# A change to a kernel

A Trainium2 kernel in raw Bass. Each change is traced through the code before it is run; then its result is given, and at the end why.

## The inputs

From the reference program:

~~~python
D_MODEL = 1024
BATCH = 1
SEQ = 256
DEPTH = 2
GRID_W = 64
CTX_LEN = 256
HEAD_DIM = 64
D_CONV = 512
CONV_K = 31
NA_HEADS = 8
NA_MAX_ROWS = 8
NA_COLS = 16
WA_HEADS = 8
WA_KV_HEADS = 2
WA_WINDOW = 128
WA_BLOCK = 128
ROPE_BASE = 10000.0
EPS = 1e-6
D_NA = NA_HEADS * HEAD_DIM
D_WA = WA_HEADS * HEAD_DIM
D_WA_KV = WA_KV_HEADS * HEAD_DIM
SPLIT_SIZES = (2 * D_CONV, D_CONV, D_NA, D_NA, D_NA, D_NA, D_WA, D_WA_KV, D_WA_KV, D_WA, 3 * D_MODEL)
D_IN = sum(SPLIT_SIZES)
SPLIT_POINTS = tuple(int(v) for v in np.cumsum(SPLIT_SIZES)[:-1])
SPLIT_STARTS = (0,) + SPLIT_POINTS
NSA_HEADS = 8
NSA_GROUPS = 2
CMP_BLOCK = 32
CMP_STRIDE = 16
CMP_HIDDEN = 256
SEL_BLOCK = 64
SEL_TOPK = 8
NSA_WINDOW = 512
SWA_HEADS = 8
SWA_GROUPS = 2
SWA_WINDOW = 128
FOX_HEADS = 8
FOX_GATE_BIAS = 3.0
Q_BLOCK = 128
REL_BUCKETS = 32
REL_MAX_DIST = 128
D_FF = 2816
N_BRANCH = 3
LN_EPS = 1e-5
DN_ALPHA = (2 * DEPTH) ** 0.25
DN_BETA = (8 * DEPTH) ** -0.25
W_A = NSA_HEADS * HEAD_DIM
def setup_inputs(seed=0):
    out = dict(first_inputs(seed))
    for name, value in second_inputs(seed + 1).items():
        if name != "x":
            out[name + "_2"] = value
    return out
def setup_inputs(seed=0):
    import zlib
    import numpy as np
    out = dict(_drawn_inputs(seed))
    spreads = {}
    factors = {'ctx': 3.548,
     'norm_g': 8.0,
     'b_ada': 5.718,
     'conv_b': 8.0,
     'cln_g': 8.0,
     'cln_b': 8.0,
     'na_q_norm': 8.0,
     'na_k_norm': 8.0,
     'na_rpb': 8.0,
     'wa_q_norm': 8.0,
     'wa_k_norm': 8.0,
     'wa_sink': 8.0,
     'cmp_pe_k_2': 8.0,
     'cmp_pe_v_2': 7.578,
     'cmp_k_w1_2': 3.358,
     'cmp_k_w2_2': 3.446,
     'swa_sinks_2': 8.0,
     'fox_b_f_2': 64.0,
     'b_gate_2': 64.0}
    for name, (base, spread) in spreads.items():
        noise = np.random.default_rng([zlib.crc32(name.encode()), seed]).standard_normal(out[name].shape)
        drawn = base * np.exp(spread * noise) if base else spread * noise
        out[name] = jnp.asarray(drawn.astype(out[name].dtype))
    for name, factor in factors.items():
        out[name] = (out[name] * factor).astype(out[name].dtype)
    return out
~~~

## The kernel

This version passes the check below. Parts that the changes do not touch are left out, as marked.

~~~python
from contextlib import ExitStack
import numpy as np
import concourse.bass as bass
from concourse import mybir
F32 = mybir.dt.float32
F32R = mybir.dt.float32r
ALU = mybir.AluOpType
ACT = mybir.ActivationFunctionType
AX = mybir.AxisListType
P = 128
D = 1024
KT = D // P
S = 256
DEPTH = 2
DH = 64
# ... lines 16 to 25 left out
NC_CMP = 15
# ... lines 27 to 34 left out
KCMP, VCMP, KSLC, VSLC, KWIN, VWIN = (512 + 128 * i for i in range(6))
GA = 1280
QB, KB, VB = 1304, 1816, 1944
QC, KC, VC, FC = 2072, 2584, 3096, 3608
ADA_CHUNKS = 12
GLU_CHUNKS = 4
QKV_CHUNKS = 10
GATE_CHUNKS = 2
MERGE_CHUNKS = 6
# ... lines 44 to 50 stand in the diff
CHUNKS = DEPTH * (CHUNKS1 + CHUNKS2)
def _columns(sizes):
    at, out = 0, {}
    for name, n in sizes:
        out[name] = (at, at + n)
        at += n
    return out, at
CONSTS, N_CONST = _columns([
    ("ident", 128), ("ones_model", 128), ("ones_conv", 128), ("head_mean", 128),
    ("rotate", 128), ("upto", 2 * 256), ("cos", 256), ("sin", 256), ("band", 2 * 256), ("zeros", 256),
    ("causal", 256), ("causal_band", 256), ("cmp_mask", 2 * NC_CMP), ("na_mask", 64),
    ("flip", 128), ("fold", 2 * NC_CMP), ("flip_rows", 128), ("bucket", 511)])
N_RESIDENT = CONSTS["bucket"][0]
RUN = 5 * 31 + GRID_W
# ... lines 65 to 74 left out
        self.sem, self.n = sem, 0
def build(nc, wstream, xT, ctxT, cT, consts, vecs, rpb, rel, out):
    ctx = ExitStack()
    with ctx:
        names = {}
        def sb(name, shape, dt=F32, stack=ctx, side="left"):
            names[name] = names.get(name, 0) + 1
            if names[name] > 1:
                name = f"{name}_{names[name]}"
            return stack.enter_context(nc.sbuf_tensor(name, shape, dt, side=side))
        def count(name):
            return Count(ctx.enter_context(nc.semaphore(name)))
# ... lines 87 to 97 left out
        psum = ctx.enter_context(nc.psum_tensor("psum", [P, 4096], F32))
        def const(name, rows=P):
            a, b = CONSTS[name]
            return cst[0:rows, a:b]
        def par(layer, name):
            a, b = VECS[name]
            return vec[:, layer, a:b]
# ... lines 105 to 107 left out
        chunk_done = count("chunk_done")
        acc_free = count("acc_free")
        loaded = count("loaded")
        step = count("step")
        read = count("read")
        mixed = count("mixed")
        gpart = count("gpart")
        hpart = count("hpart")
        lpart = count("lpart")
# ... lines 117 to 124 left out
        upper = count("upper")
        lower = count("lower")
        added = count("added")
        parted = count("parted")
        normed = count("normed")
        rotated = count("rotated")
        sined = count("sined")
# ... lines 132 to 137 stand in the diff
        def load_one(sp, i, s):
            c = g0[0] + s + RING
            sp.wait_ge(split_done.sem, 2 * (c - RING + 1) + 4 * i)
            sp.wait_ge(landed[c % 2].sem, 16 * (c // 2 + i))
            sp.dma_start(ring[:, (c + 2 * i) % RING, :], wstream[c + 2 * i]).then_inc(landed[c % 2].sem, 16)
        def round_next(act, i, s):
            c = g0[0] + s + 1
            act.wait_ge(landed[c % 2].sem, 16 * (c // 2 + i + 1))
            if c > 1 or not isinstance(i, int) or i:
                act.wait_ge(chunk_done.sem, c - 1 + 2 * i)
            for half in range(2):
                round_half(act, c, i, half)
        def round_half(act, c, i, half):
            h = slice(half * HALF, (half + 1) * HALF)
            act.activation(w_hi[:, c % 2, h], ring[:, (c + 2 * i) % RING, h], ACT.Copy).then_inc(hi_done.sem, 1)
        def rest_next(dve, i, s):
            c = g0[0] + s + 1
            for half in range(2):
                rest_half(dve, c, i, half)
        def rest_half(dve, c, i, half):
            h = slice(half * HALF, (half + 1) * HALF)
            dve.wait_ge(hi_done.sem, 2 * c + 1 + half + 4 * i)
            dve.tensor_tensor(w_lo[:, c % 2, h], ring[:, (c + 2 * i) % RING, h],
                              w_hi[:, c % 2, h].bitcast(F32), ALU.subtract).then_inc(split_done.sem, 1)
# ... lines 162 to 179 left out
        def acc(s, n, at=0):
            a = 2048 * ((g0[0] + s) % 2) + at
            return psum[:, a:a + n]
# ... lines 183 to 192 left out
        def pe_columns(pe, i, s, hi, lo, tok, kt=KT, before=None):
# ... lines 194 to 205 left out
        def pe_side_by_side(pe, hi, lo, before, tok=S):
            pe_acc(pe, 0, 0)
            pe_half(pe, 0, 0, 1)
            for k in range(KT):
                before(k)
                for m in range(2):
                    mm = three(pe, acc(0, tok, m * 512), slice((m * KT + k) * P, (m * KT + k + 1) * P), g0[0] % 2,
                               hi(k), lo(k), k == 0, k == KT - 1)
            mm.then_inc(chunk_done.sem, 1)
        def pe_rows(pe, i, s, tok, cols):
# ... lines 216 to 228 left out
        def pe_stacked(pe, i, s, o, both, first, last):
# ... lines 230 to 237 left out
        def model_operand(tok):
            return (lambda k: x_hi[:, k, 0:tok]), (lambda k: x_lo[:, k, 0:tok])
        def used(n):
            g0[0] += n
# ... lines 242 to 244 left out
                def _(sp):
                    for c in range(RING):
                        if c >= 2:
                            sp.wait_ge(landed[c % 2].sem, 16 * (c // 2))
                        sp.dma_start(ring[:, c, :], wstream[c]).then_inc(landed[c % 2].sem, 16)
                @block.scalar
                def _(act):
                    act.dma_start(c_in[:], cT).then_inc(loaded.sem, 16)
                    act.wait_ge(landed[0].sem, 16)
                    for half in range(2):
                        h = slice(half * HALF, (half + 1) * HALF)
                        act.activation(w_hi[:, 0, h], ring[:, 0, h], ACT.Copy).then_inc(hi_done.sem, 1)
                    act.wait_ge(loaded.sem, 16)
                    act.activation(c_in[:], c_in[:], ACT.Silu).then_inc(step.sem, 1)
                @block.vector
                def _(dve):
                    for half in range(2):
                        h = slice(half * HALF, (half + 1) * HALF)
                        dve.wait_ge(hi_done.sem, 1 + half)
                        dve.tensor_tensor(w_lo[:, 0, h], ring[:, 0, h], w_hi[:, 0, h].bitcast(F32),
                                          ALU.subtract).then_inc(split_done.sem, 1)
            step.n, loaded.n = 1, 16
        def mod_stage(mod, rows, layer, scratch, tables):
            b, r0, s0, lb = step.n, rooted.n, scaled_x.n, loaded.n
# ... lines 269 to 271 left out
                def _(sp):
                    if layer == 0:
                        sp.wait_ge(read.sem, read.n + 2)
                        sp.dma_start(table, tables[2][:]).then_inc(loaded.sem, 16)
                        sp.wait_ge(loaded.sem, lb + 16)
                @block.tensor
                def _(pe):
                    for t in range(3 * KT):
                        mm = pe.transpose(psum[:, 4 * t:4 * t + 4], rows[:, t * P:t * P + P], const("ident")[0:4, 0:4])
                    mm.then_inc(step.sem, 1)
                    if layer == 0:
                        pe.matmul(psum[0:2 * HEADS, 2048:2048 + 511], tables[0][:], tables[1][:], start=True, stop=True
                                  ).then_inc(read.sem, 1)
                @block.scalar
                def _(act):
                    inverse_root(act, psum[:, 1024:1024 + 2 * S], rs[:], eps_col, r0)
                    if layer == 0:
                        act.wait_ge(read.sem, read.n + 1)
                        act.activation(tables[2][:], psum[0:2 * HEADS, 2048:2048 + 511], ACT.Copy).then_inc(read.sem, 1)
# ... lines 291 to 323 left out
                def _(dve):
                    dve.memset(c_both[:].bitcast(F32), 0.0).then_inc(step.sem, 1)
                    dve.wait_ge(step.sem, b + 1)
                    dve.tensor_copy(c_both[:, :, 0:2], c_in[:]).then_inc(step.sem, 1)
                    dve.wait_ge(step.sem, b + 2)
                    dve.tensor_tensor(c_both[:, :, 2:4], c_in[:], c_both[:, :, 0:2].bitcast(F32), ALU.subtract
                                      ).then_inc(step.sem, 1)
# ... lines 331 to 385 left out
                def _(dve):
                    for j in range(n):
                        rest_next(dve, j // 2, j % 2)
# ... lines 389 to 401 left out
        def model_norm(mod, scales, scratch):
            m0, u0, l0, s0 = mixed.n, upper.n, lower.n, scaled_x.n
# ... lines 404 to 459 left out
            def dve(self, dve, c):
                dve.wait_ge(step.sem, self.b + 1)
                for k in range(KT):
                    dve.tensor_tensor(x[:, k, 0:S], x[:, k, 0:S], self.mean, ALU.subtract).then_inc(centred.sem, 1)
                if self.more:
                    rest_half(dve, c, 0, 0)
        def layer_norm(layer, which):
            gains, biases = par(layer, f"ln{which}_g"), par(layer, f"ln{which}_b")
            r0, s0, u0, l0 = rooted.n, scaled_x.n, upper.n, lower.n
            c = g0[0] + 1
            def src(k):
# ... lines 471 to 508 left out
        class Attention:
# ... lines 510 to 575 left out
                        pe.wait_ge(taken.sem, self.at(taken, u["pair"] - 2))
# ... lines 577 to 583 left out
            def dve(self, dve, t):
# ... lines 585 to 628 left out
                if v in self.ends and self.halves:
                    pair = self.steps[v]["pair"]
# ... lines 631 to 634 left out
                elif v in self.ends:
                    pair = self.steps[v]["pair"]
# ... lines 637 to 671 left out
        def attention_buffers(st, keys, turned_at=None, side="left"):
# ... lines 673 to 706 left out
                def _(sp):
                    if layer == 0:
                        sp.dma_start(x[:, :, 0:S], xT).then_inc(stored.sem, 16)
                        sp.dma_start(x[:, :, S:2 * S], ctxT).then_inc(stored.sem, 16)
                    load_ahead(sp, n)
# ... lines 712 to 872 left out
            def _(dve):
                dve.memset(eps_col, EPS)
                dve.memset(ln_eps_col, LN_EPS)
        start_stage(c_in)
        def block1(layer):
            tok = 2 * S if layer == 0 else S
            sets = tok // S
            with ExitStack() as st:
# ... lines 881 to 883 left out
                with ExitStack() as st5:
# ... lines 885 to 888 left out
                    with ExitStack() as st2:
                        rows = sb("rows", [4, 3 * D], stack=st2)
# ... lines 891 to 931 left out
        def glu_stage(layer, cpad, glu_gate, tok, norm, na_bias):
            sets = tok // S
            n = GLU_CHUNKS
            lb, f0, p0 = loaded.n, parted.n, hpart.n
            raw = NA_COLS + 256 - HEADS * RUN
            bank = [2048 * ((g0[0] + h // 2) % 2) + 1024 + 512 * (h % 2) for h in range(HEADS)]
            with nc.Block() as block:
                @block.sync
                def _(sp):
                    for a in range(2):
                        off = (layer * HEADS * 15 + 5 - a) * 31 + 15 - (GRID_W - 1)
                        sp.dma_start(na_bias[a * GRID_W:(a + 1) * GRID_W, raw:].rearrange("p (h r) -> p h r", h=HEADS),
                                     bass.AP(rpb.tensor, off, [[1, GRID_W], [15 * 31, HEADS], [1, RUN]])
                                     ).then_inc(loaded.sem, 16)
                    load_ahead(sp, n)
                @block.tensor
                def _(pe):
                    hi, lo = model_operand(tok)
                    for j in range(n):
# ... lines 951 to 954 left out
                        if j % 2 == 0:
                            pe.wait_ge(loaded.sem, lb + 32)
                            for h in range(2 * j, 2 * j + 4):
                                if h >= 4:
                                    pe.wait_ge(hpart.sem, p0 + h - 3)
                                rows = bass.AP(na_bias.tensor, na_bias.offset + raw + h * RUN,
# ... lines 961 to 965 left out
                def _(act):
                    norm.act(act)
                    for j in range(n):
# ... lines 969 to 972 left out
                        if j < 2:
                            wide = acc(j % 2, 1024 if j == 0 else 2 * tok).rearrange("p (m t) -> p m t", m=2)
# ... lines 975 to 983 left out
                def _(pool):
                    pool.memset(cpad[:, :, :, 0:PAD], 0.0)
                    pool.memset(cpad[:, :, :, PAD + S:], 0.0)
                    norm.pool(pool)
# ... lines 988 to 1017 left out
        def qkv_stage(layer, tok, cpad, conv_out, nq, nk, nv, wq, wk, wv, tmp, st):
# ... lines 1019 to 1021 left out
            plan = [(1, 2 * S, nk[:, 0:2, :]), (1, 2 * S, nk[:, 2:4, :]), (3, 2 * S, wk[:, :, :]),
# ... lines 1023 to 1031 left out
            cb, b, r0, w0, n0, t0, s0, f0, c0, d0 = (c.n for c in (
# ... lines 1033 to 1040 left out
            with nc.Block() as block:
                @block.sync
                def _(sp):
                    load_ahead(sp, n)
# ... lines 1045 to 1095 left out
                def _(dve):
# ... lines 1097 to 1102 left out
                    for j in range(n):
# ... lines 1104 to 1112 left out
                        for c in range(cuts[j], cuts[j + 1]):
                            ct, k = taps[c]
                            src = cpad[:, ct, 0:sets, k:k + S]
# ... lines 1116 to 1125 left out
                def _(pool):
                    def norm(e):
# ... lines 1128 to 1193 left out
                    def _(pe):
                        for t in range(a.length):
                            a.pe(pe, t)
                    @block.vector
                    def _(dve):
                        for t in range(a.length):
                            a.dve(dve, t)
                    @block.scalar
                    def _(act):
                        for t in range(a.length):
                            a.act_turned(act, t)
                            a.act_exp(act, t)
        for layer in range(DEPTH):
# ... lines 1207 to 1245 left out
        def ffn_stage(layer, norm, more=True, bias=None):
# ... lines 1247 to 1251 left out
            d0, v0 = tile_done.n, updated.n
# ... lines 1253 to 1255 left out
            with ExitStack() as st:
# ... lines 1257 to 1271 left out
                with nc.Block() as block:
                    @block.sync
                    def _(sp):
                        if bias:
                            bias.sync(sp)
                        each_chunk(sp, min(up + down, CHUNKS + 1 - RING - g0[0]), lambda i, s: load_one(sp, i, s))
# ... lines 1278 to 1338 left out
                    def _(dve):
                        if norm:
                            norm.dve(dve)
                        def chunk(i, s):
                            if not (norm and first(i, s)):
                                rest_next(dve, i, s)
                            dve.wait_ge(read.sem, r0 + s + 1 + 2 * i)
# ... lines 1346 to 1356 left out
                        for n, m in enumerate(order):
                            if n < KT - 1:
                                dve.wait_ge(tile_done.sem, d0 + n + 1)
                            else:
                                dve.wait_ge(chunk_done.sem, g0[0] + up + down)
# ... lines 1362 to 1369 left out
                    def _(pool):
                        def chunk(i, s):
                            j = 2 * i + s
                            pool.wait_ge(acc_free.sem, g0[0] + s + 1 + 2 * i)
                            pool.tensor_copy(h_hi[:, j, :], hid[:, s, :]).then_inc(upper.sem, 1)
                            pool.wait_ge(upper.sem, h0 + s + 1 + 2 * i)
                            pool.tensor_tensor(h_lo[:, j, :], hid[:, s, :], h_hi[:, j, :].bitcast(F32),
                                               ALU.subtract).then_inc(lower.sem, 1)
# ... lines 1378 to 1384 left out
        def mix_stage(layer):
            with ExitStack() as st:
                kv_cmp, prod = x[:, 0:4, S:], x[:, 0:4, S:]
                v_c = x[:, 4:8, S:]
                kkf = (x_hi[:, 0:4, S:], x_lo[:, 0:4, S:])
                qb = (x_hi[:, 4:8, S:], x_lo[:, 4:8, S:])
                qa = [sb("qa", [P, 4, S], F32R, stack=st) for _ in range(2)]
                v_b = sb("v_b", [P, 2, 160], stack=st, side="right")
                def queries(qs):
                    return [("kk", tuple(t[:, m:m + 2, :] for t in qs), DH ** -0.5) for m in (0, 2)]
                def in_place_of(qs):
# ... lines 1396 to 1412 stand in the diff
                    forget = Forget(layer, v_b, fox_bias, st)
                    bufs = attention_buffers(st, S, side="right")
                    near = Attention(nsa_steps(qa, kkc, kks, kkw, v_sw, vc, gates), in_place_of(qa), bufs,
                                     turn_bank=3072, outs=(512, 2560), halves=True)
                    attend_and_project(near, forget, [
                        *queries(qb), ("kk", (kkb[0][:], kkb[1][:]), 1.0), *queries(qc),
                        ("kk", (kkf[0][:, 0:2, :], kkf[1][:, 0:2, :]), 1.0),
                        ("kk", (kkf[0][:, 2:4, :], kkf[1][:, 2:4, :]), 1.0),
                        ("r", v_c[:, 0:4:2, :], 1.0), ("r", v_c[:, 1:4:2, :], 1.0)])
                with ExitStack() as st2:
                    y = sb("y", [P, KT, S], stack=st2)
# ... lines 1424 to 1429 left out
        def woven(steps, halves, extra=()):
            out, done = [], 0
# ... lines 1432 to 1438 left out
        def pe_half_columns(pe, j, half, hi, lo, kt, place, middle, before=None):
# ... lines 1440 to 1503 left out
        def attend_and_project(a, forget, plan):
            n = len(plan)
            u0 = upper.n
            halves = [j for j, (kind, _, _) in enumerate(plan) if kind == "kk"]
            items = woven(a.length, 2 * n, [(e, 2 * e + 1) for e in range(forget.PARTS)])
            def result(j):
                return acc(j, 512).rearrange("p (m t) -> p m t", m=2)
            with nc.Block() as block:
                @block.sync
                def _(sp):
                    load_ahead(sp, n)
# ... lines 1515 to 1532 left out
                def _(act):
                    def take(j):
                        kind, o, scale = plan[j]
# ... lines 1536 to 1548 left out
                def _(dve):
                    def take(j):
                        kind, o, scale = plan[j]
# ... lines 1552 to 1568 left out
        def attend_and_merge(a, branches, y, sg, prod, bias, moments):
# ... lines 1570 to 1576 left out
            u0, l0, a0, p0 = upper.n, lower.n, added.n, parted.n
# ... lines 1578 to 1587 left out
            with nc.Block() as block:
                @block.sync
                def _(sp):
                    load_ahead(sp, n)
# ... lines 1592 to 1651 left out
                def _(dve):
                    def y_lower(part, m):
                        dve.wait_ge(upper.sem, u0 + part + 1)
# ... lines 1655 to 1657 left out
                    def take(j):
                        kind, b, i = seq[j]
                        if kind == "out":
                            xs = x[:, 2 * i:2 * i + 2, 0:S]
                            dve.wait_ge(chunk_done.sem, g0[0] + j + 1)
                            dve.scalar_tensor_tensor(out=xs, in0=xs, scalar=DN_ALPHA,
                                                     in1=acc(j, 2 * S).rearrange("p (m t) -> p m t", m=2),
                                                     op0=ALU.mult, op1=ALU.add).then_inc(acc_free.sem, 1)
# ... lines 1666 to 1668 left out
                        dve.wait_ge(chunk_done.sem, g0[0] + j + 1)
                        for piece in range(2):
# ... lines 1671 to 1674 left out
                            dve.scalar_tensor_tensor(
                                out=prod[:, m, :] if b else dest, in0=sg[:, m, :], scalar=1.0,
                                in1=projected(j, piece).rearrange("p (m t) -> p m t", m=2), op0=ALU.add,
                                op1=ALU.mult).then_inc((parted, acc_free)[piece].sem, 1)
                        for piece in range(2 if b else 0):
# ... lines 1680 to 1685 left out
                            dve.tensor_tensor(dest, dest, prod[:, m, :], ALU.add).then_inc(added.sem, 1)
# ... lines 1687 to 1701 left out
                    for m in range(2):
                        xs = x[:, KT - 2 + m, 0:S]
                        dve.wait_ge(*((tile_done.sem, tile_done.n + 1), (chunk_done.sem, g0[0] + n))[m])
                        dve.scalar_tensor_tensor(out=xs, in0=xs, scalar=DN_ALPHA, in1=acc(n - 1, S, 512 * m),
                                                 op0=ALU.mult, op1=ALU.add).then_inc((updated, acc_free)[m].sem, 1)
                    moments.dve(dve, g0[0] + n + 1)
            parted.n += 6
            added.n += 8
            upper.n += 3
            lower.n += 3
            gpart.n += 12
# ... lines 1713 to 1843 stand in the diff
                            mm = pe.matmul(psum[:, at:at + W], rows[:, w, t * P:t * P + P], const("fold", DH),
                                           start=True, stop=True)
                    mm.then_inc(step.sem, 1)
                    pe.wait_ge(step.sem, b + 2)
                    for t in range(2):
                        mm = pe.matmul(psum[:, 0:W], par(layer, "k_w2")[:, t * P:t * P + P], hidden[:, t, :],
                                       start=t == 0, stop=t == 1)
                    for g in range(2):
                        for t in range(2):
                            mm = pe.matmul(psum[0:NC_CMP, 512 + g * DH:512 + (g + 1) * DH],
# ... lines 1854 to 1865 stand in the diff
                self.layer, self.v_b, self.fox_bias = layer, v_b, fox_bias
                self.z = sb("z", [P, 2, 3 * 8], stack=st, side="right")
                self.lf = sb("lf", [P, 2, 2 * 8], stack=st, side="right")
                self.c_col = sb("c_col", [P, 2, 8], stack=st, side="right")
                self.b, self.rb, self.m0 = step.n, read.n, mixed.n
                step.n += 9
                read.n += HEADS
# ... lines 1873 to 1875 left out
            def dve(self, dve, part):
                b, z, lf = self.b, self.z, self.lf
                zz, neg, ab = z[:, :, 0:8], z[:, :, 8:16], z[:, :, 16:24]
                if part == 0:
                    dve.tensor_tensor(zz, self.v_b[:, :, 152:160], par(self.layer, "b_f").unsqueeze(1).to_broadcast(
                        [P, 2, 8]), ALU.add).then_inc(step.sem, 1)
# ... lines 1882 to 1886 left out
                if part == 2:
                    dve.wait_ge(step.sem, b + 5)
                    dve.tensor_tensor(lf[:, :, 0:8], neg, ab, ALU.subtract).then_inc(step.sem, 1)
                    dve.tensor_tensor(lf[:, :, 8:16], ab, neg, ALU.subtract).then_inc(step.sem, 1)
# ... lines 1891 to 1895 left out
                if part > 4 and part % 2:
                    for h in range(part - 5, part - 3):
                        dve.wait_ge(read.sem, self.rb + part - 3)
                        for qt in range(2):
                            nk = P * (qt + 1)
                            dve.scalar_tensor_tensor(
# ... lines 1902 to 1904 left out
                                op0=ALU.add, op1=ALU.add).then_inc(mixed.sem, 1)
            def act(self, act, part):
                ab = self.z[:, :, 16:24]
                if part == 1:
                    act.wait_ge(step.sem, self.b + 3)
                    act.activation(ab, ab, ACT.Exp).then_inc(step.sem, 1)
                    act.wait_ge(step.sem, self.b + 4)
                    act.activation(ab, ab, ACT.Ln, bias=1.0).then_inc(step.sem, 1)
            def pe(self, pe, part):
# ... lines 1914 to 1923 left out
                if part >= 4 and part % 2 == 0:
                    if part == 4:
                        pe.wait_ge(step.sem, self.b + 9)
                    else:
                        pe.wait_ge(mixed.sem, self.m0 + 2 * (part - 4))
# ... lines 1929 to 1955 left out
        def other_steps(layer, qs, kkb, kkf, v_b, v_c, fox_bias):
            steps = []
            for pair in range(8):
# ... lines 1959 to 1961 left out
                for qt in range(2):
                    u = dict(q=[a[:, p, qt * P:qt * P + P] for a in qs[branch]], n=P * (qt + 1), at=qt * P,
                             pair=pair, first=True, last=True)
# ... lines 1965 to 1977 left out
        for layer in range(DEPTH):
# ... lines 1979 to 1982 left out
        with nc.Block() as block:
            @block.vector
            def _(dve):
                dve.wait_ge(rooted.sem, rooted.n)
                for k in range(KT):
                    dve.scalar_tensor_tensor(out=x[:, k, 0:S], in0=x[:, k, 0:S], scalar=gains[:, k:k + 1],
                                             in1=rs[:, 0:S], op0=ALU.mult, op1=ALU.mult).then_inc(scaled_x.sem, 1)
            @block.scalar
            def _(act):
                for k in range(KT):
                    act.wait_ge(scaled_x.sem, scaled_x.n + k + 1)
                    act.activation(x[:, k, 0:S], x[:, k, 0:S], ACT.Identity, bias=biases[:, k:k + 1]
                                   ).then_inc(affine.sem, 1)
            @block.sync
            def _(sp):
                for k in range(KT):
                    sp.wait_ge(affine.sem, affine.n + k + 1)
                    sp.dma_start(out[:, k, :], x[:, k, 0:S]).then_inc(stored.sem, 16)
                sp.wait_ge(stored.sem, stored.n + 16 * KT)
def _cols(w, cols):
    kt = w.shape[0] // P
    return w[:, cols].reshape(kt, P, -1, P).transpose(1, 2, 0, 3).reshape(P, -1)
# ... lines 2005 to 2008 left out
def _r(a, n):
    return np.arange(a, a + n)
def _twice(a):
    return np.concatenate([_r(a, DH), _r(a, DH), _r(a + DH, DH), _r(a + DH, DH)])
def weight_stream(v):
# ... lines 2014 to 2016 left out
    def put(a):
        nonlocal n
        out[n] = a
        n += 1
# ... lines 2021 to 2027 left out
    for l in range(DEPTH):
# ... lines 2029 to 2038 left out
        put(_rows(w, _r(WV, 128)))
# ... lines 2040 to 2042 left out
        span(v["w_o"][l], 0, D)
    for l in range(DEPTH):
        def ffn(name):
            w1, w2 = v[name + "_w1_2"][l], v[name + "_w2_2"][l]
            for t in range(FT):
                put(_cols(w1, np.concatenate([_r(t * P, P), _r(D_FF + t * P, P)])))
            for c in range(FT // 2):
# ... lines 2050 to 2058 stand in the diff
            for t in range(2):
                put(_rows(v[name][l][t * D:(t + 1) * D], _r(0, 256)))
        span(w, QB, 512)
        put(_cols(w, _twice(KB)))
        span(w, QC, 512)
        span(w, KC, 512)
        for c in (0, 256):
            put(_rows(w, _r(VC + c, 256)))
        for b, proj in enumerate(("w_br_a_2", "w_br_b_2", "w_br_c_2")):
# ... lines 2068 to 2074 left out
    def put(l, name, a):
        s, e = VECS[name]
        out[:, l, s:e] = a
# ... lines 2078 to 2087 left out
        for name, src in (("na_q", "na_q_norm"), ("na_k", "na_k_norm"), ("wa_q", "wa_q_norm"), ("wa_k", "wa_k_norm")):
# ... lines 2089 to 2092 left out
        for name, src in (("pe_k", "cmp_pe_k_2"), ("pe_v", "cmp_pe_v_2")):
# ... lines 2094 to 2102 left out
    def put(name, a):
        s, e = CONSTS[name]
        out[:a.shape[0], s:e] = a
# ... lines 2106 to 2167 left out
~~~

## The check

Each version is built for the chip and then run in the instruction-level simulator with its race detector on. The run must end, and the outputs must be finite and agree with the reference within bounds. A version can fail by a data race, a semaphore race, a deadlock, NaN or inf, wrong values, a read of memory that it has not written, or a refusal by the build. The simulator fills memory that was never written with NaN and refuses most reads of bytes that still belong to an earlier tile.

## Change 1, to the kernel above

~~~diff
--- before.py
+++ after.py
@@ -44,7 +44,7 @@
 OUT_CHUNKS = 4
 FFN_UP_CHUNKS = FT
 FFN_DOWN_CHUNKS = FT // 2
-MIX_CHUNKS = 17
+MIX_CHUNKS = 15
 CMP_CHUNKS = 4
 CHUNKS1 = ADA_CHUNKS + GLU_CHUNKS + QKV_CHUNKS + 3 * (GATE_CHUNKS + MERGE_CHUNKS) + OUT_CHUNKS
 CHUNKS2 = 2 * (FFN_UP_CHUNKS + FFN_DOWN_CHUNKS) + MIX_CHUNKS + CMP_CHUNKS + 3 * MERGE_CHUNKS + OUT_CHUNKS
@@ -132,6 +132,8 @@
         cosined = count("cosined")
         finished = count("finished")
         stored = count("stored")
+        copied = count("copied")
+        doubled = count("doubled")
         g0 = [0]
         def load_ahead(sp, n):
             each_chunk(sp, min(n, CHUNKS + 1 - RING - g0[0]), lambda i, s: load_one(sp, i, s))
@@ -1396,17 +1398,15 @@
                     return lambda p: tuple(t[:, p, :] for t in qs)
                 with ExitStack() as st2:
                     gates = sb("gates", [P, 2, 24], stack=st2)
-                    kks = [sb("kks", [P, 2, S], F32R, stack=st2) for _ in range(2)]
-                    kkw = [sb("kkw", [P, 2, S], F32R, stack=st2) for _ in range(2)]
+                    kk_sw = [sb("kk_sw", [P, 4, S], F32R, stack=st2) for _ in range(2)]
+                    kks, kkw = [a[:, 0:2] for a in kk_sw], [a[:, 2:4] for a in kk_sw]
                     v_sw = sb("v_sw", [P, 2, 256], stack=st2)
                     kkc = [sb("kkc", [P, 2, NC_CMP + 1], F32R, stack=st2) for _ in range(2)]
                     vc = sb("vc", [NC_CMP, 2, DH], stack=st2)
-                    project_stage([*queries(qa),
-                                   ("c", kv_cmp[:, 0:2, :], 1.0), ("c", kv_cmp[:, 2:4, :], 1.0),
-                                   ("kk", (kks[0][:], kks[1][:]), 1.0), ("kk", (kkw[0][:], kkw[1][:]), 1.0),
-                                   ("r", v_sw[:], 1.0), ("r", v_b[:], 1.0)], layer_norm(layer, 1))
                     with ExitStack() as st3:
-                        compress_stage(layer, kv_cmp, kkc, vc, v_b, gates, st3)
+                        project_and_compress(layer, [("kv", kv_cmp, 1.0), ("kd", tuple(a[:] for a in kk_sw), 1.0),
+                                                     *queries(qa), ("r", v_sw[:], 1.0), ("r", v_b[:], 1.0)],
+                                             layer_norm(layer, 1), kkc, vc, v_b, gates, st3)
                     qc = [sb("qc", [P, 4, S], F32R, stack=st, side="right") for _ in range(2)]
                     kkb = [sb("kkb", [P, 2, S], F32R, stack=st, side="right") for _ in range(2)]
                     fox_bias = [sb("fox_bias", [P, HEADS, P * (qt + 1)], stack=st, side="right") for qt in range(2)]
@@ -1713,131 +1713,61 @@
             tile_done.n += 1
             updated.n += 1
             used(n)
-        def project_stage(plan, norm):
-            n = len(plan)
-            u0 = upper.n
-            halves = [j for j, (kind, _, _) in enumerate(plan) if kind == "kk"]
-            def result(j):
-                wide = 2 if norm and j == 0 else 1
-                return acc(j % 2, 512 * wide).rearrange("p (m t) -> p m t", m=2)[:, :, 0:S]
-            with nc.Block() as block:
-                @block.sync
-                def _(sp):
-                    load_ahead(sp, n)
-                @block.tensor
-                def _(pe):
-                    for j, (kind, o, _) in enumerate(plan):
-                        if kind == "r":
-                            pe_rows(pe, j // 2, j % 2, S, o.shape[2])
-                        elif norm and j == 0:
-                            pe_side_by_side(pe, *model_operand(S), lambda k: norm.before(pe, k))
-                        else:
-                            pe_columns(pe, j // 2, j % 2, *model_operand(S), S)
-                @block.scalar
-                def _(act):
-                    if norm:
-                        norm.act(act)
-                    for j, (kind, o, scale) in enumerate(plan):
-                        if j or not norm:
-                            round_next(act, j // 2, j % 2)
-                        act.wait_ge(chunk_done.sem, g0[0] + j + 1)
-                        act.wait_ge(acc_free.sem, g0[0] + j)
-                        a = result(j)
-                        if kind in "cr":
-                            act.activation(o, a[:, :, 0:o.shape[2]], ACT.Copy, scale=scale).then_inc(acc_free.sem, 1)
-                        else:
-                            act.activation(o[0], a, ACT.Copy, scale=scale).then_inc(upper.sem, 1)
-                @block.vector
-                def _(dve):
-                    if norm:
-                        norm.dve(dve)
-                    for j, (kind, o, scale) in enumerate(plan):
-                        if j or not norm:
-                            rest_next(dve, j // 2, j % 2)
-                        if kind in "cr":
-                            continue
-                        a = result(j)
-                        dve.wait_ge(upper.sem, u0 + halves.index(j) + 1)
-                        dve.scalar_tensor_tensor(out=o[1], in0=a, scalar=scale, in1=o[0].bitcast(F32), op0=ALU.mult,
-                                                 op1=ALU.subtract).then_inc(acc_free.sem, 1)
-            upper.n += len(halves)
-            used(n)
-        def compress_stage(layer, kv_cmp, kkc, vc, v_b, gates, st):
+        def project_and_compress(layer, plan, norm, kkc, vc, v_b, gates, st):
             flat = sb("flat", [P, 4, CMP_T // 2, NC_CMP], stack=st)
             sb("half_line", [P, HALF_LINE], stack=st)
             both = sb("both", [P, 2, CMP_T // 2, P], F32R, stack=st)
             rows = sb("rows", [DH, 2, 256], stack=st)
             hidden = sb("hidden", [P, 4, 2 * NC_CMP], stack=st)
             W = 2 * NC_CMP
-            n = CMP_CHUNKS
-            rb, hb, lb, b, gb = read.n, hpart.n, lpart.n, step.n, gpart.n
+            n, m = len(plan), CMP_CHUNKS
+            kv_cmp, kk_sw = plan[0][1], plan[1][1]
+            low, high = slice(0, DH), slice(DH, P)
+            u0, rb, hb, lb, b, gb = upper.n, read.n, hpart.n, lpart.n, step.n, gpart.n
+            c0, d0 = copied.n, doubled.n
+            halves = [j for j, (kind, _, _) in enumerate(plan) if kind in ("kd", "kk")]
+            def result(j):
+                wide = 2 if j == 0 else 1
+                return acc(j % 2, 512 * wide).rearrange("p (m t) -> p m t", m=2)[:, :, 0:S]
             def o_of(w):
                 return psum[:, 1024 + 512 * w:1024 + 512 * w + 256]
             with nc.Block() as block:
                 @block.sync
                 def _(sp):
-                    load_ahead(sp, n)
+                    def double(t):
+                        sp.dma_start(t[high, 0:4:2], t[low, 0:4:2]).then_inc(doubled.sem, 16)
+                        sp.dma_start(t[low, 1:4:2], t[high, 1:4:2]).then_inc(doubled.sem, 16)
+                    for j in range(n + m):
+                        load_one(sp, j // 2, j % 2)
+                        if j == 1:
+                            sp.wait_ge(copied.sem, c0 + 1)
+                            sp.wait_ge(acc_free.sem, g0[0] + 1)
+                            double(kv_cmp)
+                        if j == 3:
+                            sp.wait_ge(upper.sem, u0 + 1)
+                            sp.wait_ge(copied.sem, c0 + 3)
+                            sp.wait_ge(acc_free.sem, g0[0] + 2)
+                            for part in kk_sw:
+                                double(part.bitcast(F32))
+                    sp.wait_ge(doubled.sem, d0 + 96)
                 @block.gpsimd
                 def _(pool):
                     pool.memset(both[:].bitcast(F32), 0.0).then_inc(gpart.sem, 1)
-                @block.vector
-                def _(dve):
-                    for part in kkc:
-                        dve.memset(part[:, :, NC_CMP:].bitcast(F32), 0.0)
-                    for w in range(4):
-                        pe_ = par(layer, "pe_k" if w < 2 else "pe_v")
-                        for a in range(2):
-                            r = slice(a * DH, a * DH + DH)
-                            for half in range(2):
-                                src = kv_cmp[r, w, :].rearrange("p (b t) -> p t b", t=16)
-                                src = src[:, a:16:2, half:half + NC_CMP]
-                                tp = slice(8 * half, 8 * half + 8)
-                                dve.tensor_tensor(flat[r, w, tp, :], src,
-                                                  pe_[r, tp].unsqueeze(2).to_broadcast([DH, 8, NC_CMP]), ALU.add
-                                                  ).then_inc(read.sem, 1)
-                    for w in range(2):
-                        for g in range(2):
-                            dve.wait_ge(hpart.sem, hb + 2 * w + g + 1)
-                            dve.tensor_tensor(both[:, w, :, 32 + g * NC_CMP:32 + (g + 1) * NC_CMP],
-                                              flat[:, 2 * w + g, :, :],
-                                              both[:, w, :, g * NC_CMP:(g + 1) * NC_CMP].bitcast(F32), ALU.subtract
-                                              ).then_inc(lpart.sem, 1)
-                    for j in range(n):
-                        rest_next(dve, j // 2, j % 2)
-                    dve.wait_ge(step.sem, b + 4)
-                    dve.tensor_tensor(kkc[1][:, :, 0:NC_CMP], psum[:, 0:W].rearrange("p (g c) -> p g c", g=2),
-                                      kkc[0][:, :, 0:NC_CMP].bitcast(F32), ALU.subtract).then_inc(step.sem, 1)
-                    dve.tensor_copy(vc[:], psum[0:NC_CMP, 512:512 + 2 * DH].rearrange("p (g d) -> p g d", g=2)
-                                    ).then_inc(step.sem, 1)
-                @block.scalar
-                def _(act):
-                    act.activation(gates[:], v_b[:, :, 128:152], ACT.Sigmoid)
-                    act.wait_ge(read.sem, rb + 16)
-                    act.wait_ge(gpart.sem, gb + 1)
-                    for w in range(2):
-                        for g in range(2):
-                            act.activation(both[:, w, :, g * NC_CMP:(g + 1) * NC_CMP], flat[:, 2 * w + g, :, :],
-                                           ACT.Copy).then_inc(hpart.sem, 1)
-                    for j in range(n):
-                        round_next(act, j // 2, j % 2)
-                        if j % 2:
-                            act.wait_ge(chunk_done.sem, g0[0] + j + 1)
-                            act.activation(rows[:, j // 2, :], o_of(j // 2)[0:DH, :], ACT.Copy
-                                           ).then_inc(acc_free.sem, 2)
-                    act.wait_ge(step.sem, b + 1)
-                    act.activation(hidden[:], psum[:, 2048:2048 + 4 * W].rearrange("p (j c) -> p j c", j=4),
-                                   ACT.Gelu_apprx_tanh).then_inc(step.sem, 1)
-                    act.wait_ge(step.sem, b + 3)
-                    act.activation(kkc[0][:, :, 0:NC_CMP], psum[:, 0:W].rearrange("p (g c) -> p g c", g=2), ACT.Copy
-                                   ).then_inc(step.sem, 1)
                 @block.tensor
                 def _(pe):
+                    for j, (kind, o, _) in enumerate(plan):
+                        if kind == "r":
+                            pe_rows(pe, j // 2, j % 2, S, o.shape[2])
+                        elif j == 0:
+                            pe_side_by_side(pe, *model_operand(S), lambda k: norm.before(pe, k))
+                        else:
+                            pe_columns(pe, j // 2, j % 2, *model_operand(S), S)
                     pe.wait_ge(lpart.sem, lb + 4)
-                    for j in range(n):
+                    for j in range(m):
                         w = j // 2
-                        pe_stacked(pe, w, j % 2, o_of(w), lambda k: both[:, w, KT * (j % 2) + k, :], j % 2 == 0,
-                                   j % 2 == 1)
-                    pe.wait_ge(acc_free.sem, g0[0] + n)
+                        pe_stacked(pe, (n + j) // 2, (n + j) % 2, o_of(w), lambda k: both[:, w, KT * (j % 2) + k, :],
+                                   j % 2 == 0, j % 2 == 1)
+                    pe.wait_ge(acc_free.sem, g0[0] + n + m)
                     for w in range(2):
                         for t in range(2):
                             at = 2048 + (2 * w + t) * W
@@ -1854,12 +1784,104 @@
                                            hidden[:, 2 + t, g * NC_CMP:(g + 1) * NC_CMP],
                                            par(layer, "v_w2")[:, t * DH:t * DH + DH], start=t == 0, stop=t == 1)
                     mm.then_inc(step.sem, 1)
+                @block.scalar
+                def _(act):
+                    norm.act(act)
+                    for j, (kind, o, scale) in enumerate(plan):
+                        if j:
+                            round_next(act, j // 2, j % 2)
+                        act.wait_ge(chunk_done.sem, g0[0] + j + 1)
+                        act.wait_ge(acc_free.sem, g0[0] + j)
+                        a = result(j)
+                        if kind == "r":
+                            act.activation(o, a[:, :, 0:o.shape[2]], ACT.Copy).then_inc(acc_free.sem, 1)
+                        elif kind == "kk":
+                            act.activation(o[0], a, ACT.Copy, scale=scale).then_inc(upper.sem, 1)
+                        else:
+                            t = o if kind == "kv" else o[0]
+                            act.activation(t[low, 0:4:2], a[low], ACT.Copy).then_inc(copied.sem, 1)
+                            act.activation(t[high, 1:4:2], a[high], ACT.Copy
+                                           ).then_inc((acc_free if kind == "kv" else upper).sem, 1)
+                        if j == 4:
+                            act.wait_ge(read.sem, rb + 16)
+                            act.wait_ge(gpart.sem, gb + 1)
+                            for w in range(2):
+                                for g in range(2):
+                                    act.activation(both[:, w, :, g * NC_CMP:(g + 1) * NC_CMP], flat[:, 2 * w + g, :, :],
+                                                   ACT.Copy).then_inc(hpart.sem, 1)
+                    for j in range(m):
+                        round_next(act, (n + j) // 2, (n + j) % 2)
+                        if j == 0:
+                            act.wait_ge(acc_free.sem, g0[0] + n)
+                            act.activation(gates[:], v_b[:, :, 128:152], ACT.Sigmoid)
+                        if j % 2:
+                            act.wait_ge(chunk_done.sem, g0[0] + n + j + 1)
+                            act.activation(rows[:, j // 2, :], o_of(j // 2)[0:DH, :], ACT.Copy
+                                           ).then_inc(acc_free.sem, 2)
+                    act.wait_ge(step.sem, b + 1)
+                    act.activation(hidden[:], psum[:, 2048:2048 + 4 * W].rearrange("p (j c) -> p j c", j=4),
+                                   ACT.Gelu_apprx_tanh).then_inc(step.sem, 1)
+                    act.wait_ge(step.sem, b + 3)
+                    act.activation(kkc[0][:, :, 0:NC_CMP], psum[:, 0:W].rearrange("p (g c) -> p g c", g=2), ACT.Copy
+                                   ).then_inc(step.sem, 1)
+                @block.vector
+                def _(dve):
+                    def flatten():
+                        dve.wait_ge(doubled.sem, d0 + 32)
+                        for w in range(4):
+                            pe_ = par(layer, "pe_k" if w < 2 else "pe_v")
+                            for a in range(2):
+                                r = slice(a * DH, a * DH + DH)
+                                for half in range(2):
+                                    src = kv_cmp[r, w, :].rearrange("p (b t) -> p t b", t=16)
+                                    src = src[:, a:16:2, half:half + NC_CMP]
+                                    tp = slice(8 * half, 8 * half + 8)
+                                    dve.tensor_tensor(flat[r, w, tp, :], src,
+                                                      pe_[r, tp].unsqueeze(2).to_broadcast([DH, 8, NC_CMP]), ALU.add
+                                                      ).then_inc(read.sem, 1)
+                    def lower_flat():
+                        for w in range(2):
+                            for g in range(2):
+                                dve.wait_ge(hpart.sem, hb + 2 * w + g + 1)
+                                dve.tensor_tensor(both[:, w, :, 32 + g * NC_CMP:32 + (g + 1) * NC_CMP],
+                                                  flat[:, 2 * w + g, :, :],
+                                                  both[:, w, :, g * NC_CMP:(g + 1) * NC_CMP].bitcast(F32),
+                                                  ALU.subtract).then_inc(lpart.sem, 1)
+                    norm.dve(dve)
+                    for part in kkc:
+                        dve.memset(part[:, :, NC_CMP:].bitcast(F32), 0.0)
+                    for j in range(n + m):
+                        if j:
+                            rest_next(dve, j // 2, j % 2)
+                        if j in halves:
+                            _, o, scale = plan[j]
+                            dve.wait_ge(upper.sem, u0 + halves.index(j) + 1)
+                            if plan[j][0] == "kk":
+                                dve.scalar_tensor_tensor(out=o[1], in0=result(j), scalar=scale, in1=o[0].bitcast(F32),
+                                                         op0=ALU.mult, op1=ALU.subtract).then_inc(acc_free.sem, 1)
+                            else:
+                                dve.wait_ge(copied.sem, c0 + 2)
+                                for r, which, done in ((low, slice(0, 4, 2), copied), (high, slice(1, 4, 2), acc_free)):
+                                    dve.tensor_tensor(o[1][r, which], result(j)[r], o[0][r, which].bitcast(F32),
+                                                      ALU.subtract).then_inc(done.sem, 1)
+                        if j == 3:
+                            flatten()
+                        if j == 4:
+                            lower_flat()
+                    dve.wait_ge(step.sem, b + 4)
+                    dve.tensor_tensor(kkc[1][:, :, 0:NC_CMP], psum[:, 0:W].rearrange("p (g c) -> p g c", g=2),
+                                      kkc[0][:, :, 0:NC_CMP].bitcast(F32), ALU.subtract).then_inc(step.sem, 1)
+                    dve.tensor_copy(vc[:], psum[0:NC_CMP, 512:512 + 2 * DH].rearrange("p (g d) -> p g d", g=2)
+                                    ).then_inc(step.sem, 1)
+            upper.n += len(halves)
+            copied.n += 3
+            doubled.n += 96
             gpart.n += 1
             read.n += 16
             hpart.n += 4
             lpart.n += 4
             step.n += 6
-            used(n)
+            used(n + m)
         class Forget:
             PARTS = 12
             def __init__(self, layer, v_b, fox_bias, st):
@@ -2050,9 +2072,9 @@
                 put(w2[c * 256:(c + 1) * 256].reshape(2, P, KT, P).transpose(1, 0, 2, 3).reshape(P, -1))
         w = v["w_in_2"][l]
         ffn("ffn1")
+        for pair in ((KCMP, VCMP), (KSLC, KWIN)):
+            put(_cols(w, np.concatenate([_r(c, 128) for c in pair])))
         span(w, QA, 512)
-        for c in (KCMP, VCMP, KSLC, KWIN):
-            put(_cols(w, _twice(c)))
         put(_rows(w, np.concatenate([_r(VSLC, 128), _r(VWIN, 128)])))
         put(_rows(w, np.concatenate([_r(VB, 128), _r(GA, 24), _r(FC, 8)])))
         for name in ("cmp_k_w1_2", "cmp_v_w1_2"):
~~~

### Trace

1. Hunks, in order.
   - `MIX_CHUNKS` goes from 17 to 15.
   - New counts `copied` and `doubled`.
   - `mix_stage`: `kks`/`kkw` become slices of two `kk_sw` buffers `[P, 4, S]` F32R. Two stages become one, `project_and_compress`, with plan kv, kd, kk, kk, r, r.
   - `project_stage` goes and its loops move into the new function. SP gains six SBUF-to-SBUF copies on `doubled`; ACT gains half-partition copies and DVE half-partition subtractions, on `copied`, `upper`, `acc_free`.
   - `compress_stage` bodies move into the same Block, with chunk indices `n + j`.
   - Counter updates: `copied` 3, `doubled` 96, `used(n + m)`.
   - Weight stream: two chunks of paired column blocks replace four doubled ones and come before `QA`.

2. Chunk count and order. The old stage used 2 + 2 + 2 + 2 = 8, and `attend_and_project` uses 2 + 1 + 2 + 1 + 1 + 1 + 1 = 9, giving 17. The new stage has 6, so 6 + 9 = 15. The stream puts (KCMP,VCMP), (KSLC,KWIN), QA as 512 columns, the two row chunks, then the four `cmp` chunks. The plan reads kv, kd, two queries, r, r, then m = 4. They match.

3. Do the halves land where the readers expect them? Chunk 0 has m=0 = K and m=1 = V, with group 0 on partitions 0-63 and group 1 on 64-127. `t[low, 0:4:2]` fills w = 0 and 2 (group 0 of K and V); `t[high, 1:4:2]` fills w = 1 and 3. `double` copies low to high for w = 0, 2 and high to low for w = 1, 3. That rebuilds the doubled layout of `_twice`, with w<2 keys as `flatten` assumes. For `kk_sw`, slots 0:2 are KSLC and 2:4 are KWIN, agreeing with `kks, kkw`.

4. Operand legality. ACT reads PSUM partitions 0-63 or 64-127 and writes the same SBUF partitions. The DVE subtraction has one PSUM input and one SBUF input, both starting at the same partition. The copies go from F32 to F32 through `part.bitcast(F32)`, so no cast is asked of a hardware-generated DMA. Partition comes from dim 0 only. All legal.

5. PSUM. With g0 even, `result(0)` spans banks 0 and 1, result(1) bank 4, result(2) bank 0. `o_of` uses banks 2 and 3. Could `pe_stacked` overwrite anything that the norm still reads in banks 2 and 3? PE first waits `lpart.sem, lb + 4`; those increments follow `norm.dve` on DVE, and their `hpart` inputs follow `norm.act` on ACT. Closed by that wait.

6. `acc_free`, by hand.
   - j=0: ACT's second copy gives g0+1.
   - j=1: ACT copies to `copied` c0+2 and `upper` u0+1; DVE waits for both, its low subtraction gives c0+3 and its high one g0+2.
   - j=2: ACT waits g0+2, then DVE gives g0+3. j=3 gives g0+4; j=4, 5 give g0+5, g0+6 from ACT.
   - The `rows` copies add 2 twice: g0+10, which is PE's `g0[0] + n + m`.

   Does freeing on only the second of two copies leave the first unfinished? The Trainium skill describes ScalarE and VectorE queues as strict FIFO, and the first copy stands ahead of the second. Each value of `copied` has one possible writer, since DVE's increment waits for c0+2. Closed.

7. Can SP stall the weights? `load_one` at j=3 waits for split_done 2*(g0+4), given by DVE's `rest_next` at j=2. At j=1 SP waits for c0+1 and g0+1, which ACT gives after chunk 0. At j=3 it waits for u0+1, c0+3 and g0+2, all given at j=1. None depends on a later load. DVE's `flatten` needs only the j=1 copies, and ACT's wait for `rb + 16` at j=4 follows the DVE `flatten` of j=3. No cycle.

8. `doubled`. SP at j=1 issues two copies of `kv_cmp`, each `then_inc(doubled.sem, 16)`: d0+32 in full. At j=3 it issues four copies of `kk_sw` on the same semaphore: d0+96. DVE runs `dve.wait_ge(doubled.sem, d0 + 32)` and then reads `kv_cmp`. Can the later four contribute to that 32?

9. For the wait to mean the `kv_cmp` copies, they would have to be complete before SP issues the `kk_sw` copies, or SP would have to issue the `kk_sw` copies only after the DVE wait is over. Between `double(kv_cmp)` and `double(part...)` SP executes `load_one` for j=2 and j=3, with waits on `split_done` and `landed`, then the waits on `upper`, `copied` and `acc_free`. None is a wait on `doubled`. Is there an indirect path? SP's strongest wait on DVE is split_done 2*(g0+4), signalled at j=2. `flatten`, the only consumer of d0+32, stands after `rest_next` and the subtraction of j=3, so SP does not need it. `landed` counts the ring loads only. No path orders the first pair's completion before the second batch's issue.

10. Does one issuing queue give the order? The Trainium skill states in its DMA page that completion is not FIFO per issuing engine, and that each participating engine adds its own +1 as its share lands; with two DMAs in flight on one semaphore, a wait can pass before the earlier has landed. With 64 partitions each copy uses 16 engines. A case: the first pair has posted 28 of its 32, and fast engines have posted 4 of the `kk_sw` copies. The value is d0+32, the DVE wait passes, and `flatten` reads doubled halves of `kv_cmp` whose last shares are missing. So d0+32 can be met by different sets of increments.

11. The final `sp.wait_ge(doubled.sem, d0 + 96)` is the full total, so it is sound, and the Block's end comes after it; `kk_sw` readers in later Blocks are covered. Two copies sharing the 32 are also sound alone, being awaited by their sum. The fault is only the intermediate threshold with a second batch in flight.

12. Remaining places. `both` is zeroed by the pool engine and ACT waits `gb + 1` before writing it. The sigmoid on `v_b` waits for `acc_free` g0+n, after the j=5 copy. The load count needs no cap: at least 18 + 4 + 33 chunks follow this stage. `nsa_steps` indexes the new slices in lines left out; the verdict does not rest on them.

13. Weighing. Layout, counts, banks and liveness close. The one open fault is `doubled`: it is structural, since no printed wait separates the batches, and it exists whether or not the simulated timing makes the bytes stale. In a particular run the first copies would probably land early enough for right values, but the semaphore check concerns which increments can meet the wait. A semaphore race at `dve.wait_ge(doubled.sem, d0 + 32)` is forecast, ahead of any data race following from it.

Verdict before the run: it fails with a semaphore race (chance of passing: 10 in 100).

### Result

The version failed with a semaphore race.

~~~text
SemaphoreRace: DVE (I-12064) waits for semaphore $132 doubled >= 32, which can be met by SP (I-11469) (incremented it to 16), SP (I-11470) (incremented it to 32) and also by SP (I-11482) (incremented it to 80), SP (I-11483) (incremented it to 96): on hardware the wait may pass after either.
~~~

## Trying a fix

Steps 8 to 10 found this. `I-12064` is DVE's `d0 + 32` wait; `I-11469` and `I-11470` are the `kv_cmp` copies, `I-11482` and `I-11483` later `kk_sw` copies. SP must see 32 before issuing the second batch; one wait there supplies it without another semaphore.

~~~diff
--- before.py
+++ after.py
@@ -1748,4 +1748,5 @@
                             sp.wait_ge(copied.sem, c0 + 3)
                             sp.wait_ge(acc_free.sem, g0[0] + 2)
+                            sp.wait_ge(doubled.sem, d0 + 32)
                             for part in kk_sw:
                                 double(part.bitcast(F32))
~~~

The four later copies now follow completion of the two that DVE counts, so none can help to meet `d0 + 32`. The new wait rests only on copies already issued at j=1, so it adds no cycle and no change of totals. The remaining risk is a second fault that the first one hid, in values or in left-out lines such as `nsa_steps`; the printed counts closed by hand, so passing is likelier. Chance of passing: 85 in 100.

The patched version passed the check.

The run confirms that SP's wait for `d0 + 32` removes the race; the patched version was not run on a chip. It is a cure: the first pair has landed before the other four copies are issued. It gives up the overlap of the two batches, and the loads from `j == 4` on stand behind that wait too. "SP must see 32" is too strong: the `kk_sw` copies could instead count on a semaphore of their own.

## Why change 1 failed

The deciding rule is on the Trainium skill's DMA page: completion is not FIFO per issuing engine. Before the change nothing relied on it here: `_twice` doubled the columns in the weight stream, and `project_stage` ended its Block before `compress_stage` read `kv_cmp`. A chip could be harmed: `flatten` may read doubled halves not yet landed.

The trace in hindsight. Steps 8 to 10 decided it, and they hold. Step 8's question is answered by the result. Step 6 rests on FIFO queue order read as completion order. The patched version, which keeps the `acc_free` and PSUM lines, shows no failure there in the simulator.

To carry over. When a change adds a second batch of DMAs on a semaphore, check that the second batch's increments are ordered after the wait for the first batch's smaller total, or after the increments that this wait counts; if they are ordered after neither, that wait is racy even from a single issuing queue.
